# A change to a kernel

A Trainium2 kernel in raw Bass. Each change is traced through the code before it is run; then its result is given, and at the end why.

## The inputs

From the reference program:

~~~python
D_MODEL = 1024
BATCH = 1
SEQ = 256
DEPTH = 2
GRID_W = 64
CTX_LEN = 256
N_EVEN = (DEPTH + 1) // 2
N_ODD = DEPTH // 2
N_MOD = 6
A_HEAD_DIM = 64
A_WIDTH = D_MODEL // 2
A_HEADS = A_WIDTH // A_HEAD_DIM
DECAY_RANK = 64
ICLR_RANK = 64
GATE_RANK = 128
DECAY_SCALE = math.exp(-0.5)
GN_EPS = 64e-5
A_PROJ = 3 * A_WIDTH + 2 * DECAY_RANK + 2 * ICLR_RANK + GATE_RANK
A_SPLITS = (A_WIDTH, 2 * A_WIDTH, 3 * A_WIDTH,
            3 * A_WIDTH + DECAY_RANK, 3 * A_WIDTH + 2 * DECAY_RANK,
            3 * A_WIDTH + 2 * DECAY_RANK + ICLR_RANK, 3 * A_WIDTH + 2 * DECAY_RANK + 2 * ICLR_RANK)
B_WIDTH = D_MODEL // 2
B_BLOCK_DIM = 64
B_BLOCKS = B_WIDTH // B_BLOCK_DIM
CONV_W = 4
LRU_C = 8.0
EVEN_PROJ = A_PROJ + 2 * B_WIDTH
EVEN_MIX = A_WIDTH + B_WIDTH
C_QK_DIM = 64
C_V_DIM = 2 * C_QK_DIM
C_HEADS = D_MODEL // C_V_DIM
C_WIDTH = C_HEADS * C_V_DIM
Q_BLOCK = 128
ROPE_BASE = 10000.0
N_KEYS = 128
N_EXPERTS = N_KEYS * N_KEYS
PEER_HEADS = 8
PEER_QDIM = 256
~~~

The reference program's inputs, by name, type and shape:

~~~text
x: float32 [1, 256, 1024]
c: float32 [1, 1024]
ctx: float32 [1, 256, 1024]
c_ctx: float32 [1024]
w_mod: float32 [2, 1024, 6144]
b_mod: float32 [2, 6144]
even_w_in: float32 [1, 1024, 2944]
even_mu: float32 [1, 1920]
even_w_out: float32 [1, 1024, 1024]
rwkv_w0: float32 [1, 2, 512]
rwkv_w_up: float32 [1, 2, 64, 512]
rwkv_a0: float32 [1, 2, 512]
rwkv_a_up: float32 [1, 2, 64, 512]
rwkv_g_up: float32 [1, 128, 512]
rwkv_k_k: float32 [1, 512]
rwkv_k_a: float32 [1, 512]
rwkv_r_k: float32 [1, 8, 64]
rwkv_ln_w: float32 [1, 512]
rwkv_ln_b: float32 [1, 512]
lru_conv_w: float32 [1, 4, 512]
lru_conv_b: float32 [1, 512]
lru_wa: float32 [1, 2, 8, 64, 64]
lru_ba: float32 [1, 2, 512]
lru_wx: float32 [1, 2, 8, 64, 64]
lru_bx: float32 [1, 2, 512]
lru_lam: float32 [1, 2, 512]
attn_w_qkv: float32 [1, 1024, 3072]
attn_q_g: float32 [1, 64]
attn_k_g: float32 [1, 64]
attn_lam_q1: float32 [1, 64]
attn_lam_k1: float32 [1, 64]
attn_lam_q2: float32 [1, 64]
attn_lam_k2: float32 [1, 64]
attn_sub_g: float32 [1, 128]
attn_w_o: float32 [1, 1024, 1024]
peer_w_q: float32 [2, 1024, 2048]
peer_keys: float32 [2, 2, 128, 128]
peer_u: float32 [2, 16384, 1024]
peer_v: float32 [2, 16384, 1024]
~~~

## The kernel

This version passes the check below. Parts that the changes do not touch are left out, as marked.

~~~python
import math
from contextlib import ExitStack
import numpy as np
import concourse.bass as bass
from concourse import mybir
F32 = mybir.dt.float32
U32 = mybir.dt.uint32
ALU = mybir.AluOpType
ACT = mybir.ActivationFunctionType
AX = mybir.AxisListType.X
P = 128
D = 1024
KD = D // P
TILES = 4
TOK = TILES * P
SEG = TOK // 2
HEADS = 8
HD = 64
AW = HEADS * HD
PAIRS = AW // P
# ... lines 21 to 33 left out
LEVELS = 7
N_EXPERTS = 16384
TOPK = 16
# ... lines 37 to 40 left out
class Chain:
    def __init__(self, eng, sem):
        self.eng, self.sem, self.n = eng, sem, 0
    def __call__(self, ins):
        ins.then_inc(self.sem, 1)
        self.n = self.n + 1
        self.eng.wait_ge(self.sem, self.n)
class Phase:
# ... lines 49 to 54 left out
    def sb(self, name, shape, dt=F32):
        return self.stack.enter_context(self.nc.sbuf_tensor(f"{name}_{Phase.made}", shape, dt))
    def sems(self, *names):
        new = [self.nc.alloc_semaphore(f"{n}_{Phase.made}") for n in names]
        self.handles += new
        return new
    def __enter__(self):
        return self
    def __exit__(self, *why):
        if why[0] is None and self.handles:
            self.nc.clear_and_free_semaphores(self.handles)
            self.nc.all_engine_barrier()
        return self.stack.__exit__(*why)
def constants():
    i = np.arange(P)
    t, j = i[:, None], i[None, :]
    half = P // 2
    centre = [(t < half) * 1.0, (t >= half) * 1.0]
# ... lines 73 to 83 stand in the diff
    for axis, pos in enumerate((n // 64, n % 64)):
        ang = (pos[:, None].astype(np.float32) * inv[None].astype(np.float32)).astype(np.float64)
        tab[:, 0, axis] = np.cos(ang)[:, None]
        tab[:, 1, axis, 0], tab[:, 1, axis, 1] = -np.sin(ang), np.sin(ang)
    f = np.float32
    return {
        "c_ident": np.eye(P, dtype=f),
        "c_sel": (t % 32 == np.arange(2)[None]).astype(f),
        "c_tri": tri.astype(f),
        "c_ends": np.ascontiguousarray(ends.astype(f)),
        "c_seen": seen.astype(f),
        "c_level": lev,
        "c_blocks": ((t // HD) == (j // HD)).astype(f),
        "c_iota": np.tile(np.arange(TOPK, dtype=f), (P, 1)),
        "c_rope": np.ascontiguousarray(tab.reshape(2, P, 2, 64).transpose(1, 0, 2, 3)),
    }
def modulation(nc, a, ident, X, scol, sel, z, zT, wring, spare, modcol, load_next):
    HALVES, RING = 2 * FIRST_CHUNKS, MOD_RING
    TURN = 4
    with Phase(nc) as ph:
# ... lines 104 to 106 left out
        row = ph.sb("row", [2, 2 * D])
# ... lines 108 to 110 left out
        ps = ph.ps
        c_in, sel_in, b_in, scol_zero, scol_done, tanh_done, half_done, silu_done, part_mm, acc_done, sums_mm, row_done, col_mm, col_done = ph.sems(
            "c_in", "sel_in", "b_in", "scol_zero", "scol_done", "tanh_done", "half_done", "silu_done", "part_mm", "acc_done", "sums_mm", "row_done", "col_mm", "col_done")
        ss_done, mean_done, std_done, root_done, z_done, tr_mm, ev_done, zt_done = ph.sems(
            "ss_done", "mean_done", "std_done", "root_done", "z_done", "tr_mm", "ev_done", "zt_done")
        w_in = ph.sems(*[f"wmod0_in{i}" for i in range(RING)])
        x_in = ph.sems(*[f"x_in{t}" for t in range(TILES)])
        ident_in, = ph.sems("ident_in")
        with nc.Block() as block:
            @block.sync
            def _(sp):
                sp.dma_start(cin[:], a["cvec"]).then_inc(c_in, 16)
                for t in range(TILES):
                    sp.dma_start(X[:, t], a["x_tok"][t]).then_inc(x_in[t], 16)
# ... lines 125 to 136 left out
            def _(act):
                act.wait_ge(c_in, 16)
                nc.scalar.activation(ctanh[:], cin[:], ACT.Tanh, scale=0.5).then_inc(tanh_done, 1)
                for t in range(TILES):
                    act.wait_ge(x_in[t], 16)
                    nc.scalar.activation(z[:, t], X[:, t], ACT.Square, accum_out=ss[:, t:t + 1]).then_inc(ss_done, 1)
                act.wait_ge(mean_done, 1)
                nc.scalar.activation(ss[:], ss[:], ACT.Sqrt).then_inc(std_done, 1)
                def turned(gs):
                    for g in gs:
                        act.wait_ge(tr_mm, g + 1)
                        t, half = g // 2, 4 * (g % 2)
                        nc.scalar.activation(zT[:, half:half + 4, t * P:(t + 1) * P],
                                             ps[:, TURN + g % 4].rearrange("p (c t) -> p c t", c=4), ACT.Copy).then_inc(ev_done, 1)
                def copy_part(n):
# ... lines 152 to 154 left out
                    nc.scalar.activation(acc[:, n % 2], ps[:, n % 2], ACT.Copy).then_inc(acc_done, 1)
# ... lines 156 to 164 left out
            def _(dve):
# ... lines 166 to 178 left out
                for t in range(TILES):
                    nc.vector.tensor_scalar(z[:, t], X[:, t], ss[:, t:t + 1], None, ALU.mult).then_inc(z_done, 1)
                dve.wait_ge(b_in, 32)
                for n in range(FIRST_CHUNKS):
                    dve.wait_ge(sums_mm, n + 1)
                    cols = slice(n * 512, (n + 1) * 512)
# ... lines 185 to 256 left out
        nc.tensor.matmul(bank, ident, rhs, start=True, stop=True)
# ... lines 258 to 264 left out
def normalise(nc, ident, X, mod, modcol, zT, z, load_next):
    BANK = lambda k, seg: 4 * seg + k // 2
    with Phase(nc) as ph:
        ss = ph.sb("ss", [P, TILES])
        row = ph.sb("row", [2, 2 * D])
        ps = ph.ps
        row_in, ss_done, mean_done, std_done, root_done, z_done, tr_mm, col_mm, col_done = ph.sems(
            "row_in", "ss_done", "mean_done", "std_done", "root_done", "z_done", "tr_mm", "col_mm", "col_done")
        source = lambda k, seg: ps[:, BANK(k, seg), (k % 2) * SEG:(k % 2) * SEG + SEG]
        with nc.Block() as block:
# ... lines 275 to 279 left out
            def _(act):
                for t in range(2):
                    nc.scalar.activation(z[:, t], X[:, t], ACT.Square, accum_out=ss[:, t:t + 1]).then_inc(ss_done, 1)
# ... lines 283 to 289 left out
            def _(dve):
                for t in range(2, TILES):
                    nc.vector.tensor_tensor_reduce(z[:, t], X[:, t], X[:, t], 1.0, 0.0, ALU.mult, ALU.add, ss[:, t:t + 1]).then_inc(ss_done, 1)
# ... lines 293 to 297 left out
                for t in range(TILES):
                    nc.vector.tensor_scalar(z[:, t], X[:, t], ss[:, t:t + 1], None, ALU.mult).then_inc(z_done, 1)
# ... lines 300 to 307 left out
            def _(pe):
# ... lines 309 to 311 left out
                for t in range(TILES):
# ... lines 313 to 315 left out
                    for k in range(KD):
                        at = (k % 2) * SEG + (t % 2) * P
# ... lines 318 to 320 left out
def project_even(nc, a, ident, zT, paR, rkv, kk, low, xb, gateF, wmod, wmod_in, wring, w_in, gw, gcol, gate_in):
    RING, PADS, BANKS, SEGW = IN_RING, 3, 4, SEG + 4
# ... lines 323 to 326 left out
    with Phase(nc) as ph:
# ... lines 328 to 334 left out
        ps = ph.ps
        turn_mm, turned, ss_done, std_done = ph.sems("turn_mm", "turned", "ss_done", "std_done")
        c_in, mm_done, evac_done, pad_used, own, zero_done = ph.sems(
            "c_in", "mm_done", "evac_done", "pad_used", "prj_dve", "zero_done")
        with nc.Block() as block:
            @block.sync
            def _(sp):
                sp.dma_start(mu[:, 0], a["mu"]).then_inc(c_in, 16)
                sp.dma_start(cw[:], a["conv"]).then_inc(c_in, 16)
                sp.dma_start(k_k[:], a["rows"][:, 0]).then_inc(c_in, 16)
# ... lines 345 to 371 left out
            def _(act):
                act.wait_ge(zero_done, 1)
                for c in range(IN_CHUNKS):
                    act.wait_ge(mm_done, c + 1)
                    if c < PADDED:
                        if c >= PADS:
                            act.wait_ge(pad_used, c - PADS + 1)
                        bank = ps[:, c % BANKS].rearrange("p (s t) -> p s t", s=2)
                        nc.scalar.activation(pads[:, c % PADS, :, 2:2 + SEG], bank, ACT.Copy).then_inc(evac_done, 1)
# ... lines 381 to 383 left out
                    for g in TURNED.get(c, ()):
                        act.wait_ge(turn_mm, g + 1)
                        nc.scalar.activation(rkv[:, g % 3, g // 3], ps[:, 6 + g % 2], ACT.Copy).then_inc(turned, 1)
# ... lines 387 to 433 left out
def rglru(nc, a, xb, gateF, yT, mod, scol, sel, wmod, wmod_in, rows, row_out, gw, gcol, gate_in):
    with Phase(nc) as ph:
# ... lines 436 to 447 left out
        brow, row = rows[0:2], rows[32:34]
        ps = ph.ps
        scol_zero, scol_ready, part_mm, acc_done, sums_mm, row_done = ph.sems(
            "scol_zero", "scol_ready", "part_mm", "acc_done", "sums_mm", "row_done")
        b_in = ph.sems(*[f"brow_in{i}" for i in range(SLOTS)])
# ... lines 453 to 455 left out
        spx, spe, spl, gate_mm, th_done, la_done, a_done, v_done, m_done, ix_done, own = ph.sems(
            "sp_abs", "sp_exp", "sp_ln", "gate_mm", "th_done", "la_done", "a_done", "v_done",
            "m_done", "ix_done", "lru_dve")
        with nc.Block() as block:
# ... lines 460 to 509 left out
            def _(act):
# ... lines 511 to 521 left out
                def copy_part(n):
# ... lines 523 to 525 left out
                    nc.scalar.activation(acc[:, n % 2], ps[:, 4 + n % 2], ACT.Copy).then_inc(acc_done, 1)
# ... lines 527 to 602 left out
def rwkv_scan(nc, a, ident, low, rkv, kk, O, KT, rows_out):
    UNITS = [(0, 0), (1, 1), (0, 1), (1, 0), (0, 2), (1, 3), (0, 3), (1, 2)]
    NU = len(UNITS)
    seen_tile = {}
    for n, (_, t) in enumerate(UNITS):
        seen_tile.setdefault(t, n)
    with Phase(nc) as ph:
# ... lines 610 to 616 stand in the diff
        lr = ph.sb("lr", [P, 2, 2, TOK])
        lw = ph.sb("lw", [P, AW])
        na = ph.sb("na", [P, AW])
        t1 = ph.sb("t1", [P, AW])
        ex = ph.sb("ex", [P, 3, AW])
        qt = ph.sb("qt", [P, AW])
        rb = ph.sb("rb", [P, AW])
        qb = ph.sb("qb", [P, 2, HEADS, 2, HD])
        bn = ph.sb("bn", [P, 2, AW])
        kb = ph.sb("kb", [P, 2, AW])
        ends = ph.sb("ends", [P, 2, PAIRS, 2])
        qrF = ph.sb("qrF", [P, 2, PAIRS, 2, P])
        bF = ph.sb("bF", [P, 2, PAIRS, P])
# ... lines 630 to 647 stand in the diff
            "up_in", "c_in", "lr0_zero", "lr1_zero", "state_zero", "pre_done", "lora_mm", "lora_th", "lw_done", "na_done", "sums_mm", "exp_done", "ends_mm", "ends_done", "q_done", "rb_done",
            "bn_done", "kb_done", "qb_done", "tr_mm", "tr_done", "rwkv_pool", "rwkv_dve", "ae_mm", "bf_mm", "seen_done", "bv_mm", "bv_done",
            "init_done", "x_mm", "x_done", "tt_done", "tv_done", "y_mm", "y_done", "wu_mm", "wu_low", "wu_high", "r_mm", "r_done", "g_mm",
            "g_done", "s0_done", "s_mm", "s_done", "o_mm", "o_done")
        half = lambda h: slice(HD * (h % 2), HD * (h % 2) + HD)
        cols = lambda h: slice(HD * h, HD * h + HD)
# ... lines 654 to 659 stand in the diff
        BF_ORDER = (2, 3, 0, 1)
        wu_heads = lambda g: WU[:, :, g * AW // 2:(g + 1) * AW // 2].rearrange("p x (h d) -> p h x d", h=4)
        wu_bank = lambda g: ps[:, g].rearrange("p (h x d) -> p h x d", h=4, x=2)
        BV_AT, SUMS_AT, TURN_AT = 2, 3, {4: (0, 1), 5: (2,), 6: (3,)}
        with nc.Block() as block:
            @block.sync
            def _(sp):
                sp.dma_start(up[:], a["up"]).then_inc(up_in, 16)
                for dst, src in ((tri[:], a["c_tri"]), (k_a[:], a["rows"][:, 1]), (ends_w[:], a["c_ends"]), (seen[:], a["c_seen"]),
                                 (level[:], a["c_level"]), (blocks[:], a["c_blocks"])):
# ... lines 670 to 673 left out
            def _(pe):
# ... lines 675 to 686 left out
                def turn(n, part):
                    d, t = UNITS[n]
                    if 0 in part:
                        pe.wait_ge(exp_done, 3 * n + 3)
                        for p in range(PAIRS):
# ... lines 692 to 694 left out
                    for i in part:
# ... lines 696 to 701 left out
                        for p in range(PAIRS):
                            m = nc.tensor.transpose(ps[:, 6 + i % 2, p * P:(p + 1) * P], src[:, p * P:(p + 1) * P], ident[:])
                        m.then_inc(tr_mm, 1)
                def scores(n, side, banks, ready, pair):
                    for h in (2 * pair, 2 * pair + 1):
                        i = 2 * (h // 4) + h % 2
                        m = nc.tensor.matmul(ps[:, banks[i], place(h):place(h) + 256], side[half(h), n % 2, pair], qrF[half(h), n % 2, pair],
# ... lines 709 to 723 left out
                for n, (d, t) in enumerate(UNITS):
                    b = n % 2
                    NE = NE2[:, b]
# ... lines 727 to 741 left out
                    for lv in range(1, LEVELS):
                        for g in range(2):
                            if g == 1 and n + 1 < NU:
                                if lv == SUMS_AT:
                                    sums(n + 1)
                                if lv in TURN_AT:
                                    turn(n + 1, TURN_AT[lv])
                            pe.wait_ge(y_done, 2 * (LEVELS * n + lv - 1) + g + 1)
                            if lv == 1:
                                pe.wait_ge(seen_done, 8 * n + 4)
                            if lv == 2:
# ... lines 753 to 762 stand in the diff
                                m = nc.tensor.matmul(ps[:, 4, cols(h)], BF[:, h, 0], rkv[:, 2, t, cols(h)], start=True, stop=True)
                            m.then_inc(bv_mm, 1)
                        for g in range(2):
                            if lv == 1:
                                pe.wait_ge(seen_done, 8 * n + 5 + g)
                            pe.wait_ge(x_done, 2 * ((LEVELS - 1) * n + lv - 1) + g + 1)
                            if lv < LEVELS - 1:
                                pe.wait_ge(tv_done, 2 * ((LEVELS - 2) * n + lv - 1) + g + 1)
# ... lines 771 to 790 stand in the diff
                        nc.tensor.matmul(ps[:, 5, pc], kb[:, b, pc], rkv[:, 2, t, pc], start=(p == 0), stop=False, skip_group_check=True)
                    pe.wait_ge(wu_low, n + 1)
                    pe.wait_ge(wu_high, n + 1)
                    for h in range(HEADS):
                        m = nc.tensor.matmul(ps[half(h), 2, pair_at(h)], W[:, cols(h)], NE[:, h, 1], start=True, stop=True)
                    m.then_inc(r_mm, 1)
                    for p in range(PAIRS):
                        pc = slice(p * P, p * P + P)
                        nc.tensor.matmul(ps[:, 4, pc], W[:, pc], bn[:, b, pc], start=True, stop=True)
                        m = nc.tensor.matmul(ps[:, 5, pc], bn[:, b, pc], U[:, pc], start=False, stop=True, skip_group_check=True)
# ... lines 801 to 803 left out
                    for p in range(PAIRS):
                        if p == PAIRS // 2:
                            pe.wait_ge(g_done, 2 * n + 1)
                            for q in range(PAIRS):
# ... lines 808 to 810 left out
                        for h in two:
                            nc.tensor.matmul(ps[half(h), 1, pair_at(h)], rkv[:, 2, t, cols(h)], BF[:, h, 1], start=True, stop=False)
                        for h in two:
                            nc.tensor.matmul(ps[half(h), 1, pair_at(h)], U[:, cols(h)], NE[:, h, 1], start=False, stop=False)
                        for h in two:
                            m = nc.tensor.matmul(ps[half(h), 1, pair_at(h)], S0[half(h), p], RpF[half(h), p], start=False, stop=True)
                    m.then_inc(o_mm, 1)
            @block.scalar
            def _(act):
# ... lines 820 to 829 left out
                def sums(n):
# ... lines 831 to 833 left out
                    act.wait_ge(sub_done, n + 1)
# ... lines 835 to 837 left out
                def turn(n, part):
                    b = n % 2
                    if 0 in part:
                        act.wait_ge(ends_mm, n + 1)
                        nc.scalar.activation(ends[:, b], ps[:, 7, 0:2 * PAIRS].rearrange("p (a b) -> p a b", b=2), ACT.Exp).then_inc(ends_done, 1)
                    for i in part:
                        act.wait_ge(tr_mm, 4 * n + i + 1)
                        if i < 2:
                            nc.scalar.activation(qrF[:, b, :, i], ps[:, 6 + i].rearrange("p (a t) -> p a t", a=PAIRS), ACT.Copy).then_inc(tr_done, 1)
                            continue
                        nc.scalar.activation((bF, kF)[i - 2][:, b], ps[:, 4 + i].rearrange("p (a t) -> p a t", a=PAIRS),
                                             ACT.Copy).then_inc(tr_done, 1)
                act.wait_ge(lr0_zero, 1)
                act.wait_ge(lr1_zero, 1)
                for d in range(2):
                    rows = slice(HD * d, HD * d + HD)
                    nc.scalar.activation(lr[rows, 0, d], low[rows, WD], ACT.Tanh).then_inc(pre_done, 1)
                    nc.scalar.activation(lr[rows, 1, d], low[rows, AD], ACT.Copy).then_inc(pre_done, 1)
# ... lines 856 to 858 left out
                for n, (d, t) in enumerate(UNITS):
                    if n + 1 < NU:
                        lora(n + 1)
                    for lv in range(1, LEVELS):
                        for g in range(2):
                            if g == 1 and n + 1 < NU:
                                if lv == SUMS_AT:
                                    sums(n + 1)
                                if lv in TURN_AT:
# ... lines 868 to 879 stand in the diff
                    act.wait_ge(wu_mm, n + 1)
                    nc.scalar.activation(wu_heads(0), wu_bank(0), ACT.Copy).then_inc(wu_low, 1)
            @block.gpsimd
            def _(pool):
                step = Chain(pool, pool_own)
                tt = nc.gpsimd.tensor_tensor
                split = lambda x: x.rearrange("p (h d) -> p h d", h=HEADS)
                def prepare(n):
# ... lines 888 to 894 left out
                    if n == 0:
# ... lines 896 to 898 left out
                        tt(qb[:, b, :, 0], split(kk[:, t]), split(ex[:, 2]), ALU.mult).then_inc(qb_done, 1)
# ... lines 900 to 919 left out
                    tt(qb[:, b, :, 0], split(kk[:, t]), split(ex[:, 2]), ALU.mult).then_inc(qb_done, 1)
                    pool.wait_ge(kb_done, n + 1)
                step(nc.gpsimd.memset(lr[:, :, 0], 0.0))
                nc.gpsimd.memset(lr[HD:HD + 1, :, 0], 1.0).then_inc(lr0_zero, 1)
                pool.wait_ge(lr0_zero, 1)
# ... lines 925 to 934 stand in the diff
                        prepare(n + 1)
            @block.vector
            def _(dve):
                step = Chain(dve, dve_own)
                tt = nc.vector.tensor_tensor
# ... lines 940 to 949 left out
                def exclusive(n):
# ... lines 951 to 953 left out
                    tt(ex[:, 2], ps[:, 6], lw[:], ALU.subtract).then_inc(sub_done, 1)
# ... lines 955 to 960 left out
                def masked(dst, bank, n, i):
                    h = heads_of(i)[0]
                    nc.vector.tensor_tensor(dst[:, h:h + 3:2].rearrange("p h a t -> p h (a t)"),
                                            ps[:, bank].rearrange("p (h t) -> p h t", h=2),
                                            seen[:, UNITS[n][0]].unsqueeze(1).broadcast_to([P, 2, 2 * P]), ALU.mult).then_inc(seen_done, 1)
# ... lines 966 to 969 left out
                    dve.wait_ge(bf_mm, 4 * n + BF_ORDER.index(i) + 1)
                    masked(BF, BF_BANKS[i], n, i)
                for n, (d, t) in enumerate(UNITS):
                    b = n % 2
                    NE = NE2[:, b]
# ... lines 975 to 982 stand in the diff
                        dve.wait_ge(y_done, 2 * (LEVELS * n + lv - 1) + g + 1)
                        nc.vector.transpose(flat(TT, g), flat(T, g)).then_inc(tv_done, 1)
# ... lines 985 to 992 stand in the diff
                    if n == 0:
                        masked_ne(0, 0)
                        masked_ne(0, 1)
                    dve.wait_ge(init_done, n + 1)
                    first_level(0)
                    masked_ne(n, 2)
                    masked_ne(n, 3)
                    first_level(1)
# ... lines 1001 to 1022 stand in the diff
                    nc.vector.tensor_tensor(S0[:], S[:, d], mid, ALU.mult).then_inc(s0_done, 1)
                    dve.wait_ge(wu_mm, n + 1)
# ... lines 1025 to 1031 stand in the diff
                                                 blocks[:].unsqueeze(1).broadcast_to([P, PAIRS, P]), ALU.mult))
                    nc.vector.tensor_tensor(GT, GT, ident[:].unsqueeze(1).broadcast_to([P, PAIRS, P]), ALU.add).then_inc(g_done, 1)
                    for e in range(2):
                        rows = slice(HD * e, HD * e + HD)
                        ins = nc.vector.tensor_copy(H[rows], ps[rows, 5].rearrange("p (a e v) -> p a e v", a=PAIRS, e=2)[:, :, e])
                        if e == 0:
                            step(ins)
                    ins.then_inc(g_done, 1)
# ... lines 1040 to 1044 left out
                    step(nc.vector.tensor_tensor(S[:, d], ps[:, 0, 0:PAIRS * HD].rearrange("p (a v) -> p a v", a=PAIRS), H, ALU.add))
# ... lines 1046 to 1052 left out
def rwkv_finish(nc, a, ident, low, rkv, O, KT, yT, mod, scol, sel):
    with Phase(nc) as ph:
        rows = ph.sb("rows", [P, 2, AW])
# ... lines 1056 to 1068 left out
        wmod_in = ph.sems(*[f"wnext_in{i}" for i in range(HALVES)])
        scol_zero, scol_ready, o_read, part_mm, acc_done, rsum_mm, rsum_done, row_done, b_in, rows_out, row_own = ph.sems(
            "scol_zero", "scol_ready", "o_read", "part_mm", "acc_done", "rsum_mm", "rsum_done", "row_done", "b_in", "rows_out", "row_own")
        ps = ph.ps
        shift_in, sq_done, sum_done, gt_done = ph.sems("shift_in", "sq_done", "sum_done", "gt_done")
        c_in, th_done, sg_done, o_mm, g_mm, var_done, std_done, rk_done, bonus_done, tr_mm, ev_done, own, pool_own = ph.sems(
# ... lines 1075 to 1078 left out
        wide = lambda x: stat(x).unsqueeze(2).broadcast_to([P, TILES * HEADS, HD])
        row = lambda i: rows[:, i].unsqueeze(1).broadcast_to([P, TILES, AW])
        with nc.Block() as block:
            @block.sync
            def _(sp):
                sp.dma_start(rows[:], a["rows"][:, 2:4]).then_inc(c_in, 16)
# ... lines 1085 to 1088 left out
                sp.dma_start(shift[:], a["rows"][0, 4].rearrange("(c p) -> p c", p=P), allow_slow_non_contiguous=True).then_inc(shift_in, 16)
# ... lines 1090 to 1095 left out
            def _(act):
                nc.scalar.activation(sg[:], low[:, GD], ACT.Tanh, scale=0.5).then_inc(th_done, 1)
                act.wait_ge(o_read, 1)
                nc.scalar.activation(sq[:], O[:], ACT.Square).then_inc(sq_done, 1)
                for c in range(4):
                    act.wait_ge(g_mm, c + 1)
                    nc.scalar.activation(gT[:, c], ps[:, c], ACT.Copy).then_inc(gt_done, 1)
                act.wait_ge(var_done, 1)
                nc.scalar.activation(st[:], st[:], ACT.Sqrt).then_inc(std_done, 1)
                for n in range(FIRST_CHUNKS):
# ... lines 1106 to 1108 left out
                    nc.scalar.activation(acc[:, n % 2], ps[:, 4 + n % 2], ACT.Copy).then_inc(acc_done, 1)
                    act.wait_ge(rsum_mm, n + 1)
                    nc.scalar.activation(row_[:, n], ps[0:2, 6 + n % 2], ACT.Copy).then_inc(rsum_done, 1)
# ... lines 1112 to 1126 left out
            def _(dve):
# ... lines 1128 to 1150 left out
                for c in range(4):
                    cols = slice(c * P, (c + 1) * P)
                    tt(O[:, :, cols], O[:, :, cols], KT[:, :, cols], ALU.add).then_inc(sum_done, 1)
# ... lines 1154 to 1188 left out
def out_and_experts(nc, a, layer, ident, tiles, weight, yT, X, mod):
    RING, DIAGS, AHEAD = 8, 4, 2
    NT = len(tiles)
    N = NT * P
# ... lines 1193 to 1202 left out
    HALF = P // 2
# ... lines 1204 to 1206 left out
    with Phase(nc) as ph:
# ... lines 1208 to 1217 left out
        eyes = ph.sb("eyes", [P, HALF])
        hcur = ph.sb("hcur", [P, D])
        gate = ph.sb("gate", [P, 2, D])
        sums = ph.sb("sums", [P, D])
# ... lines 1222 to 1229 left out
        at = ph.sb("at", [P, 2, TOPK], U32)
# ... lines 1231 to 1246 left out
        ps = ph.ps
        q_mm, q_done, s_mm, s_done = ph.sems("q_mm", "q_done", "s_mm", "s_done")
        k_in, wf_in, wq0_in, wq1_in, g2_in = ph.sems("k_in", "wf_in", "wq0_in", "wq1_in", "g2_in")
        g1_in, bc_in = ph.sems("g1_first", "g1_second"), ph.sems("bc_first", "bc_second")
        wq_in = (wq0_in, wq1_in)
        w_in = ph.sems(*[f"wout_in{k}" for k in range(KD)])
        proj_mm, ps_read, x_done, ss_done, mean_done, std_done, h_done, tr_mm, ev_done, table_done, out_own = ph.sems(
            "proj_mm", "ps_read", "x_done", "ss_done", "mean_done", "std_done", "h_done", "tr_mm", "ev_done", "table_done", "out_own")
        (c_in, routed, max_done, exp_done, dot_done, gelu_done, diag_done, mm_done, out_done, h_ready, added, route_own, unit_own,
         tile_own, pad_done) = ph.sems(
            "c_in", "routed", "max_done", "exp_done", "dot_done", "gelu_done", "diag_done", "mm_done", "out_done", "h_ready", "added",
            "route_own", "unit_own", "tile_own", "pad_done")
        row_in = ph.sems(*[f"row_in{i}" for i in range(RING)])
        eyes_done, = ph.sems("eyes_done")
        with nc.Block() as block:
            @block.sync
            def _(sp):
# ... lines 1264 to 1276 left out
                sp.wait_ge(x_done, NT)
# ... lines 1278 to 1296 left out
            def _(act):
                by_head = scores[:, 0:HEADS * NT].rearrange("p (t h) s n -> p t h s n", h=HEADS)
                def copy_query(slot, m, t0):
# ... lines 1300 to 1302 left out
                    nc.scalar.activation(qT[:, m, t0 * P:N], q_bank(m)[:, t0 * P:N], ACT.Copy).then_inc(q_done, 1)
                def copy_scores(slot, m, t0):
                    act.wait_ge(s_mm, slot * 2 + m + 1)
                    head = slot - HEADS if t0 else slot
                    nc.scalar.activation(by_head[:, t0:NT, bass.ds(head, 1), m],
                                         s_bank(m)[:, t0 * P:N].rearrange("p (t h n) -> p t h n", t=NT - t0, h=1),
                                         ACT.Copy).then_inc(s_done, 1)
# ... lines 1310 to 1320 left out
                def next_h(i):
                    nc.scalar.activation(hcur[:].unsqueeze(1), h[:, bass.ds(i, 1)], ACT.Copy).then_inc(h_ready, 1)
                def tile_end(i, last=False):
# ... lines 1324 to 1332 left out
                    nc.scalar.activation(sums[lower, 512:D], ps[upper, 1], ACT.Copy).then_inc(out_done, 1)
                def root(i):
                    act.wait_ge(x_done, i + 1)
                    nc.scalar.activation(h[:, i], X[:, tiles[i]], ACT.Square, accum_out=ss[:, i:i + 1]).then_inc(ss_done, 1)
                    act.wait_ge(mean_done, i + 1)
                    nc.scalar.activation(ss[:, i:i + 1], ss[:, i:i + 1], ACT.Sqrt).then_inc(std_done, 1)
                def turned(i):
                    for g in range(2):
                        act.wait_ge(tr_mm, 2 * i + g + 1)
                        nc.scalar.activation(hT[:, 4 * g:4 * g + 4, i * P:(i + 1) * P],
                                             ps[:, 2 + g].rearrange("p (c t) -> p c t", c=4), ACT.Copy).then_inc(ev_done, 1)
# ... lines 1344 to 1347 left out
                for head in range(AHEAD):
                    act.wait_ge(q_mm, 2 * head + 2)
                    nc.scalar.activation(qT[:, :, head * P:(head + 1) * P], ps[:, head, 0:2 * P].rearrange("p (m t) -> p m t", m=2),
                                         ACT.Copy).then_inc(q_done, 2)
                    act.wait_ge(s_mm, 2 * head + 2)
                    nc.scalar.activation((sc[:], scores[:, 1])[head], ps[:, 2 + head, 0:2 * P].rearrange("p (m n) -> p m n", m=2),
                                         ACT.Copy).then_inc(s_done, 2)
# ... lines 1355 to 1389 left out
            def _(pe):
                def query(slot, m, t0, lo, hi):
# ... lines 1392 to 1394 left out
                    cols = slice(t0 * P, N)
# ... lines 1396 to 1494 left out
            def _(dve):
# ... lines 1496 to 1548 left out
                tt(eyes[:], ident[:, upper], ident[:, lower], ALU.add).then_inc(eyes_done, 1)
                dve.wait_ge(eyes_done, 1)
                def out(i):
# ... lines 1552 to 1554 left out
                    for c in range(2):
                        cols = slice(512 * c, 512 * c + 512)
                        tt(h[:, i, cols], ps[:, PROJ_BANK(i) + c], gate[:, seg_of(i), cols], ALU.mult).then_inc(ps_read, 1)
                    dve.wait_ge(ps_read, 2 * i + 2)
                    tt(X[:, t], X[:, t], h[:, i], ALU.add).then_inc(x_done, 1)
# ... lines 1560 to 1579 left out
                def unit(i, n, scored=None):
                    dve.sem_clear(route_own)
                    step = Chain(dve, route_own)
                    nc.vector.tensor_copy(wcur[:].unsqueeze(1), weights[:, bass.ds(n, 1)]).then_inc(unit_own, 1)
# ... lines 1584 to 1599 left out
                def add(i):
# ... lines 1601 to 1606 left out
                    tt(X[:, tiles[i]], X[:, tiles[i]], sums[:], ALU.add).then_inc(added, 1)
# ... lines 1608 to 1616 left out
def attention_qkv(nc, a, zT, qk, v, wring, w_in, scol, mod_acc):
# ... lines 1618 to 1622 left out
    with Phase(nc) as ph:
# ... lines 1624 to 1629 left out
        wmod_in = ph.sems(*[f"wlate_in{i}" for i in range(LATE_RING)])
        half_done, = ph.sems("half_done")
        ps = ph.ps
        c_in, mm_done, ev_done, mean_done, std_done, own = ph.sems("c_in", "mm_done", "ev_done", "mean_done", "std_done", "qkv_dve")
        last_of = {c: max(i for i, p in enumerate(parts) if p[0] == c) for c in range(6)}
        with nc.Block() as block:
# ... lines 1636 to 1660 left out
            def _(act):
                for i, (c, t) in enumerate(parts):
                    half = slice(512 * (c % 2), 512 * (c % 2) + 512)
                    dst = v[:, t, half] if c >= 4 else qk[:, 2 + t, half] if c >= 2 else qk[:, t - 2, half]
                    act.wait_ge(mm_done, i + 1)
                    nc.scalar.activation(dst, ps[:, i % 8], ACT.Copy).then_inc(ev_done, 1)
# ... lines 1667 to 1716 left out
def attention(nc, a, ident, qk, v, oT, mod, mod_acc):
# ... lines 1718 to 1720 left out
    with Phase(nc) as ph:
# ... lines 1722 to 1741 left out
        one_done, = ph.sems("one_done")
        ps = ph.ps
        ones_done, late_mm, late_done, lb_in, late_out = ph.sems("ones_done", "late_mm", "late_done", "lb_in", "late_out")
        c_in, ls_done, lam_exp, tr_mm, tr_done, s_mm, max_done, exp_done, a_done, at_mm, at_done, pv_mm, sq_done, o_done, var_done, std_done, on_done, ot_mm, ot_done, own = ph.sems(
# ... lines 1746 to 1749 left out
        with nc.Block() as block:
# ... lines 1751 to 1761 left out
            def _(pe):
                def scores(u):
# ... lines 1764 to 1766 left out
                    for m in range(2):
                        rows = slice(HD * m, HD * m + HD)
# ... lines 1769 to 1815 left out
            def _(act):
                act.wait_ge(ls_done, 1)
                nc.scalar.activation(ls[:], ls[:], ACT.Exp).then_inc(lam_exp, 1)
                for g in range(12):
                    act.wait_ge(tr_mm, g + 1)
                    dst = qT[:, 2 * g:2 * g + 2].rearrange("p h t -> p (h t)") if g < 4 else kT[:, g - 4]
                    nc.scalar.activation(dst, ps[:, g % 6], ACT.Copy).then_inc(tr_done, 1)
# ... lines 1823 to 1835 left out
                for u in range(NU):
# ... lines 1837 to 1843 left out
                    nc.scalar.activation(aT[:, u % 2].rearrange("p k t -> p (k t)"), ps[:, TURN], ACT.Copy).then_inc(at_done, 1)
# ... lines 1845 to 1847 left out
                for g in range(4):
                    act.wait_ge(ot_mm, g + 1)
                    half = 4 * (g % 2)
# ... lines 1851 to 1903 left out
def build(nc, a, out):
    mod = nc.dram_tensor("modulation_rows", [2, 2, 6 * D], F32, kind="Internal").ap()
    with ExitStack() as ctx:
        def sb(stack, name, shape):
            return stack.enter_context(nc.sbuf_tensor(name, shape, F32))
        ident = sb(ctx, "ident", [P, P])
        X = sb(ctx, "X", [P, TILES, D])
# ... lines 1911 to 1915 left out
        with ExitStack() as layer:
            yT = sb(layer, "yT", [P, KD, TOK])
            with ExitStack() as mixer:
                low = sb(mixer, "low", [P, 3, TOK])
# ... lines 1920 to 1976 left out
def arrays(v):
    c = np.ascontiguousarray
    chunks = lambda w, n: c(w.reshape(KD, P, w.shape[-1] // n, n).transpose(2, 1, 0, 3))
    rows = lambda w: c(w.reshape(KD, P, D).transpose(1, 0, 2))
# ... lines 1981 to 1983 left out
    for g, w in enumerate((v["lru_wa"][0], v["lru_wx"][0])):
        for b in range(8):
            at = (b % 2) * HD
# ... lines 1987 to 2018 left out
def kernel(**inputs):
# ... lines 2020 to 2022 left out
    ins = arrays({k: np.asarray(x) for k, x in inputs.items()})
# ... lines 2024 to 2028 left out
~~~

## The check

Each version is built for the chip and then run in the instruction-level simulator with its race detector on. The run must end, and the outputs must be finite and agree with the reference within bounds. A version can fail by a data race, a semaphore race, a deadlock, NaN or inf, wrong values, a read of memory that it has not written, or a refusal by the build. The simulator fills memory that was never written with NaN and refuses most reads of bytes that still belong to an earlier tile.

## Change 1, to the kernel above

~~~diff
--- before.py
+++ after.py
@@ -73,11 +73,12 @@
     tri = np.stack([(t <= j) * 1.0 - centre[0], (t >= j) * 1.0 - centre[1]], 1)
     ends = np.stack([np.stack([centre[0], centre[1]], 1)[:, :, 0], np.stack([centre[1], centre[0]], 1)[:, :, 0]], 1)
     seen = np.stack([np.concatenate([t < j, t <= j], 1), np.concatenate([t > j, t >= j], 1)], 1)
-    lev = np.zeros((P, 2, LEVELS, P), np.uint32)
-    for n in range(LEVELS):
+    lev = np.zeros((P, 2, LEVELS - 1, half), np.uint32)
+    for n in range(LEVELS - 1):
         b = 1 << n
         low = ((t // (2 * b)) == (j // (2 * b))) & ((t // b) % 2 == 1) & ((j // b) % 2 == 0)
-        lev[:, 0, n], lev[:, 1, n] = low, low.T
+        for d, mask in enumerate((low, low.T)):
+            lev[:half, d, n], lev[half:, d, n] = mask[:half, :half], mask[half:, half:]
     inv = ROPE_BASE ** (-np.arange(16) / 16.0)
     n = np.arange(SEG)
     tab = np.zeros((SEG, 2, 2, 2, 16), np.float32)
@@ -610,7 +611,8 @@
         tri = ph.sb("tri", [P, 2, P])
         ends_w = ph.sb("ends_w", [P, 2, 2])
         seen = ph.sb("seen", [P, 2, 2 * P])
-        level = ph.sb("level", [P, 2, LEVELS, P], U32)
+        level = ph.sb("level", [P, 2, LEVELS - 1, HD], U32)
+        eyes = ph.sb("eyes", [P, HD])
         blocks = ph.sb("blocks", [P, P])
         k_a = ph.sb("k_a", [P, AW])
         up = ph.sb("up", [P, 2, 2, AW])
@@ -630,18 +632,19 @@
         kF = ph.sb("kF", [P, 2, PAIRS, P])
         NE2 = ph.sb("NE", [P, 2, HEADS, 2, P])
         BF = ph.sb("BF", [P, HEADS, 2, P])
-        T = ph.sb("T", [P, HEADS, P])
-        TT = ph.sb("TT", [P, HEADS, P])
-        X = ph.sb("X", [P, HEADS, P])
+        T = ph.sb("T", [P, HEADS, HD])
+        TT = ph.sb("TT", [P, HEADS, HD])
+        TTo = ph.sb("TTo", [P, HEADS, HD])
+        X = ph.sb("X", [P, HEADS, HD])
         WU = ph.sb("WU", [P, 2, AW])
         W, U = WU[:, 0], WU[:, 1]
-        RpF = X
+        RpF = X[:].rearrange("p (a b) t -> p a (b t)", b=2)
         GT = low[:, WD].rearrange("p (a t) -> p a t", a=PAIRS)
         H = low[:, AD, 0:PAIRS * HD].rearrange("p (a v) -> p a v", a=PAIRS)
         S = ph.sb("S", [P, 2, PAIRS, HD])
         S0 = ph.sb("S0", [P, PAIRS, HD])
         ps = ph.ps
-        sub_done, = ph.sems("sub_done")
+        sub_done, eyes_done = ph.sems("sub_done", "eyes_done")
         (up_in, c_in, lr0_zero, lr1_zero, state_zero, pre_done, lora_mm, lora_th, lw_done, na_done, sums_mm, exp_done, ends_mm, ends_done, q_done, rb_done, bn_done, kb_done, qb_done,
          tr_mm, tr_done, pool_own, dve_own, ae_mm, bf_mm, seen_done, bv_mm, bv_done, init_done, x_mm, x_done, tt_done, tv_done, y_mm, y_done,
          wu_mm, wu_low, wu_high, r_mm, r_done, g_mm, g_done, s0_done, s_mm, s_done, o_mm, o_done) = ph.sems(
@@ -654,6 +657,9 @@
         pair_at = lambda h: slice(P * (h // 2), P * (h // 2) + P)
         heads_of = lambda i: (4 * (i // 2) + i % 2, 4 * (i // 2) + i % 2 + 2)
         from_, into = (slice(0, HD), slice(HD, P)), (slice(HD, P), slice(0, HD))
+        blocks_of = (slice(0, HD), slice(HD, P))
+        in_bank = lambda h: slice(HD * (h % 4), HD * (h % 4) + HD)
+        bank_heads = lambda bank: ps[:, bank, 0:4 * HD].rearrange("p (h t) -> p h t", h=4)
         place = lambda h: (h % 4) // 2 * 256
         AE_BANKS, BF_BANKS = (6, 7, 4, 5), (0, 1, 2, 3)
         x_bank = lambda lv, g: (4 if lv == 1 else 0) + g
@@ -753,10 +759,11 @@
                                 pe.wait_ge(seen_done, 8 * n + 7 + g)
                             for h in range(4 * g, 4 * g + 4):
                                 if lv == LEVELS - 1:
-                                    m = nc.tensor.matmul(ps[into[d], g, cols(h)], NE[from_[d], h, 0, into[d]], T[from_[d], h, from_[d]],
+                                    m = nc.tensor.matmul(ps[into[d], g, in_bank(h)], NE[from_[d], h, 0, into[d]], T[from_[d], h],
                                                          start=True, stop=True)
-                                else:
-                                    m = nc.tensor.matmul(ps[:, x_bank(lv, g), (h % 4) * P:(h % 4) * P + P], NE[:, h, 0], T[:, h], start=True, stop=True)
+                                    continue
+                                for rows in blocks_of:
+                                    m = nc.tensor.matmul(ps[rows, x_bank(lv, g), in_bank(h)], NE[rows, h, 0, rows], T[rows, h], start=True, stop=True)
                             m.then_inc(x_mm, 1)
                         if lv == BV_AT:
                             for h in range(HEADS):
@@ -771,20 +778,30 @@
                             else:
                                 pe.wait_ge(tt_done, 2 * n + g + 1)
                             for h in range(4 * g, 4 * g + 4):
-                                if lv < LEVELS - 1:
-                                    m = nc.tensor.matmul(ps[:, 2 + g, (h % 4) * P:(h % 4) * P + P], TT[:, h], X[:, h], start=True, stop=True)
-                                else:
-                                    m = nc.tensor.matmul(ps[from_[d], 2 + g, cols(h)], X[into[d], h, 0:HD], TT[into[d], h, into[d]],
-                                                         start=True, stop=True)
+                                if lv == LEVELS - 1:
+                                    m = nc.tensor.matmul(ps[from_[d], 2 + g, in_bank(h)], X[into[d], h], TT[into[d], h], start=True, stop=True)
+                                    continue
+                                for rows in blocks_of:
+                                    m = nc.tensor.matmul(ps[rows, 2 + g, in_bank(h)], TT[rows, h], X[rows, h], start=True, stop=True)
                             m.then_inc(y_mm, 1)
                     if n + 1 < NU:
                         scores_ae(n + 1, 0)
                         scores_ae(n + 1, 1)
                     pe.wait_ge(y_done, 2 * LEVELS * (n + 1))
                     pe.wait_ge(qb_done, n + 1)
+                    wu_at = lambda h: slice((h % 4) * P, (h % 4) * P + P)
+                    right = lambda rows, h: qb[rows, b, h].rearrange("p x d -> p (x d)")
+                    def across(h):
+                        return nc.tensor.matmul(ps[into[d], h // 4, wu_at(h)], TTo[from_[d], h], right(from_[d], h),
+                                                start=False, stop=True, skip_group_check=True)
                     for h in range(HEADS):
-                        m = nc.tensor.matmul(ps[:, h // 4, (h % 4) * P:(h % 4) * P + P], TT[:, h],
-                                             qb[:, b, h].rearrange("p x d -> p (x d)"), start=True, stop=True)
+                        nc.tensor.matmul(ps[into[d], h // 4, wu_at(h)], TT[into[d], h], right(into[d], h),
+                                         start=(h % 4 == 0), stop=False, skip_group_check=True)
+                        nc.tensor.matmul(ps[from_[d], h // 4, wu_at(h)], TT[from_[d], h], right(from_[d], h), start=True, stop=True)
+                        if h >= 4:
+                            across(h - 4)
+                    for h in range(4, HEADS):
+                        m = across(h)
                     m.then_inc(wu_mm, 1)
                     for p in range(PAIRS):
                         pc = slice(p * P, p * P + P)
@@ -868,12 +885,9 @@
                                     turn(n + 1, TURN_AT[lv])
                             act.wait_ge(x_mm, 2 * ((LEVELS - 1) * n + lv - 1) + g + 1)
                             if lv < LEVELS - 1:
-                                nc.scalar.activation(X[:, 4 * g:4 * g + 4], ps[:, x_bank(lv, g)].rearrange("p (h t) -> p h t", h=4),
-                                                     ACT.Copy).then_inc(x_done, 1)
+                                nc.scalar.activation(X[:, 4 * g:4 * g + 4], bank_heads(x_bank(lv, g)), ACT.Copy).then_inc(x_done, 1)
                             else:
-                                nc.scalar.activation(X[into[d], 4 * g:4 * g + 4, 0:HD],
-                                                     ps[into[d], g, 4 * HD * g:4 * HD * g + 4 * HD].rearrange("p (h t) -> p h t", h=4),
-                                                     ACT.Copy).then_inc(x_done, 1)
+                                nc.scalar.activation(X[into[d], 4 * g:4 * g + 4], bank_heads(g)[into[d]], ACT.Copy).then_inc(x_done, 1)
                         if lv == BV_AT:
                             act.wait_ge(bv_mm, n + 1)
                             nc.scalar.activation(qb[:, n % 2, :, 1], ps[:, 4].rearrange("p (h d) -> p h d", h=HEADS), ACT.Copy).then_inc(bv_done, 1)
@@ -925,10 +939,12 @@
                 nc.gpsimd.memset(S[:], 0.0).then_inc(state_zero, 1)
                 pool.wait_ge(state_zero, 1)
                 pool.wait_ge(c_in, 16 * 6)
+                tt(eyes[:], ident[:, 0:HD], ident[:, HD:P], ALU.add).then_inc(eyes_done, 1)
+                pool.wait_ge(eyes_done, 1)
                 for n in range(NU):
                     if n >= 1:
                         pool.wait_ge(wu_mm, n)
-                    nc.gpsimd.tensor_copy(TT[:], ident[:].unsqueeze(1).broadcast_to([P, HEADS, P])).then_inc(init_done, 1)
+                    nc.gpsimd.tensor_copy(TT[:], eyes[:].unsqueeze(1).broadcast_to([P, HEADS, HD])).then_inc(init_done, 1)
                     if n == 0:
                         prepare(0)
                     if n + 1 < NU:
@@ -975,8 +991,12 @@
                     flat = lambda x, g: x[:, 4 * g:4 * g + 4].rearrange("p h t -> p (h t)")
                     def first_level(g):
                         dve.wait_ge(seen_done, 8 * n + 2 * g + 2)
-                        nc.vector.copy_predicated(TT[:, 4 * g:4 * g + 4], level[:, 1 - d, 0].unsqueeze(1).broadcast_to([P, 4, P]),
-                                                  NE[:, 4 * g:4 * g + 4, 0]).then_inc(tv_done, 1)
+                        for rows in blocks_of:
+                            ins = nc.vector.copy_predicated(TT[rows, 4 * g:4 * g + 4], level[rows, 1 - d, 0].unsqueeze(1).broadcast_to([HD, 4, HD]),
+                                                            NE[rows, 4 * g:4 * g + 4, 0, rows])
+                            if rows is blocks_of[0]:
+                                step(ins)
+                        ins.then_inc(tv_done, 1)
                         dve.wait_ge(tv_done, 2 * (LEVELS - 2) * n + g + 1)
                         nc.vector.transpose(flat(T, g), flat(TT, g)).then_inc(y_done, 1)
                     def turn_blocks(lv, g):
@@ -985,8 +1005,9 @@
                     def turn_off_blocks(g):
                         dve.wait_ge(y_done, 2 * (LEVELS * n + LEVELS - 2) + g + 1)
                         for lo in (0, HD):
-                            r, c = (slice(lo + HD // 2, lo + HD), slice(lo, lo + HD // 2))[::1 - 2 * d]
-                            ins = nc.vector.transpose(TT[c, 4 * g:4 * g + 4, r], T[r, 4 * g:4 * g + 4, c])
+                            at = lambda x: slice(lo + x.start, lo + x.stop)
+                            r, c = (slice(HD // 2, HD), slice(0, HD // 2))[::1 - 2 * d]
+                            ins = nc.vector.transpose(TT[at(c), 4 * g:4 * g + 4, r], T[at(r), 4 * g:4 * g + 4, c])
                             if lo == 0:
                                 step(ins)
                         ins.then_inc(tt_done, 1)
@@ -1001,22 +1022,20 @@
                     for i in BF_ORDER:
                         masked_bf(n, i)
                     for lv in range(1, LEVELS):
-                        mask = level[:, d, lv].unsqueeze(1).broadcast_to([P, 4, P])
+                        mask = level[:, d, min(lv, LEVELS - 2)].unsqueeze(1).broadcast_to([P, 4, HD])
                         if lv == SUMS_AT and n + 1 < NU:
                             exclusive(n + 1)
                         for g in range(2):
                             hs = slice(4 * g, 4 * g + 4)
                             dve.wait_ge(y_mm, 2 * ((LEVELS - 1) * n + lv - 1) + g + 1)
                             if lv < LEVELS - 1:
-                                nc.vector.copy_predicated(T[:, hs], mask, ps[:, 2 + g].rearrange("p (h t) -> p h t", h=4)).then_inc(y_done, 1)
+                                nc.vector.copy_predicated(T[:, hs], mask, bank_heads(2 + g)).then_inc(y_done, 1)
                                 if lv + 1 < LEVELS - 1:
                                     turn_blocks(lv + 1, g)
                                 else:
                                     turn_off_blocks(g)
                             else:
-                                nc.vector.tensor_copy(TT[from_[d], hs, into[d]],
-                                                      ps[from_[d], 2 + g, 4 * HD * g:4 * HD * g + 4 * HD].rearrange("p (h t) -> p h t", h=4)
-                                                      ).then_inc(y_done, 1)
+                                nc.vector.tensor_copy(TTo[from_[d], hs], bank_heads(2 + g)[from_[d]]).then_inc(y_done, 1)
                     mid = ends[:, b, :, 0:1].broadcast_to([P, PAIRS, HD])
                     tail = ends[:, b, :, 1:2].broadcast_to([P, PAIRS, HD])
                     dve.wait_ge(ends_done, n + 1)
@@ -1025,7 +1044,7 @@
                     nc.vector.tensor_copy(wu_heads(1), wu_bank(1)).then_inc(wu_high, 1)
                     dve.wait_ge(r_mm, n + 1)
                     dve.wait_ge(x_done, 2 * (LEVELS - 1) * (n + 1))
-                    nc.vector.tensor_tensor(RpF[:, 0:PAIRS], ps[:, 2].rearrange("p (a t) -> p a t", a=PAIRS),
+                    nc.vector.tensor_tensor(RpF, ps[:, 2].rearrange("p (a t) -> p a t", a=PAIRS),
                                             qrF[:, b, :, 1], ALU.add).then_inc(r_done, 1)
                     dve.wait_ge(g_mm, n + 1)
                     step(nc.vector.tensor_tensor(GT, ps[:, 4].rearrange("p (a t) -> p a t", a=PAIRS),
~~~

### Trace

1. Hunks in order.
- `constants`: `c_level` becomes [128, 2, 6, 64], holding the two diagonal 64-blocks of each mask.
- Buffers: `level` shrinks, `eyes` [128, 64] is new, `T`, `TT`, `X` become [128, 8, 64], `TTo` is new, `RpF` is a view of all of `X`, and semaphore `eyes_done` is new.
- Helpers `blocks_of`, `in_bank`, `bank_heads`.
- PE x products: two half-partition matmuls per head, banks `x_bank`, columns 64*(h%4).
- PE y products: the same, banks 2+g. PE wu: three matmuls per head in banks 0 and 1.
- ACT copies of x into `X`.
- Pool builds `eyes` and initialises `TT`.
- DVE `first_level`, `turn_off_blocks`, masked copies, the `TTo` copy and the `RpF` add.

2. Masks. Does any level lose ones outside the kept blocks? Level n pairs blocks of b = 2^n. For n = 5, 2b = 64, so every one lies inside a diagonal 64-block. `lev[:half, d, n], lev[half:, d, n]` keeps both. Level 6 (b = 64) is dropped, and lv = 6 never uses its mask: `min(lv, LEVELS - 2)` gives 5, in range, and the branch is an unmasked copy. `level` and the array agree in shape. The lines that declare DRAM inputs are left out.

3. `eyes`. Pool writes `tt(eyes[:], ident[:, 0:HD], ident[:, HD:P], ALU.add).then_inc(eyes_done, 1)`, then waits for 1 before broadcasting to [128, 8, 64]. Partition 70 gets a one at local column 6, which is right. `ident` comes into the phase and the old `TT` copy on Pool already read it at this point. The wait also orders the broadcast copy's read of `eyes` after the add. All operands are SBUF.

4. `first_level`. For rows 0:64 and 64:128, `TT[rows, 4g:4g+4]`, the broadcast mask and `NE[rows, 4g:4g+4, 0, rows]` are all [64, 4, 64] and start in one quadrant. Could `tv_done` fire with the first half unfinished? The first half goes through `step(ins)`, which waits on `dve_own`; only the second increments `tv_done`. Counts per unit: 2 here plus 2 each from `turn_blocks` for lv 2 to 5, so 10 = 2*(LEVELS-2). The wait `2 * (LEVELS - 2) * n + g + 1` is 1 and 2 for n = 0, and 71 and 72 for n = 7. `step` is a running count, so extra steps keep it consistent.

5. Block transposes. `flat(T, g)` is now [128, 256]. The transpose works in 32x32 blocks and 64-wide heads keep them aligned. In `turn_off_blocks` for d = 0, lo = 64: r = 32:64, c = 0:32, so `TT[64:96, heads, 32:64]` receives the transpose of `T[96:128, heads, 0:32]`. That is partition base lo and local columns, as the packed layout needs. For d = 1 the reversed slice swaps them. The two halves are separated by `step`, and `tt_done` rises once per g.

6. x and y, lv 1 to 5. Old products were full but masked to diagonal 64-blocks, and `T` was block diagonal. Now `NE[rows, h, 0, rows]` against `T[rows, h]` yields exactly that block at `ps[rows, bank, 64*(h%4)]`. Both halves are written, so ACT's `bank_heads` read of 128 partitions, columns 0:256, meets only written data. Two matmuls in one bank land in different quadrants. The `start=True` of a later head clears bits only; the Trainium skill's PSUM page says data stays, and no x or y head accumulates.

7. x and y, lv 6. x writes `ps[into[d], g, in_bank(h)]` and ACT reads `bank_heads(g)[into[d]]`: same rows and columns. y computes X[into]^T TT[into], rows from_, columns into, which is the transpose of the off-diagonal inverse. DVE copies that to `TTo[from_[d], hs]`. Complete `TT[into]` needs the off-blocks, and PE waits `tt_done` 2n+g+1 in that branch. `m.then_inc` after the `continue` sits outside the head loop, so counts hold.

8. wu algebra. Output rows into need TT[into]^T right(into) plus TTo[from_]^T right(from_); rows from_ need only TT[from_]. The three calls do this, each with lhsT and rhs on the same 64 partitions. Is `TTo` complete? PE waits `y_done` 14(n+1); per unit the increments are 2 from `first_level` and 12 from lv 1 to 6, the last two being the `TTo` copies. `across` reads only rows just written for this d.

9. wu accumulation bits. Bank 0, d = 0: h = 0 on rows 64:128 has start=True, clearing the bank's bits in those quadrants, stale x bits included. h = 1, 2, 3 start False onto clear bits, so they overwrite and set. The from_ matmuls use start=True on rows 0:64, other quadrants, so they do not clear the open sums. `across(0)` comes only after h = 4, when no further start touches bank 0 on rows 64:128; it adds. Bank 1 opens at h = 4 and its `across` calls follow h = 7. No sum is cleared midway, closed by the quadrant rule on the PSUM page.

10. Could two row tiles collide in one bank and quadrant? Between the into matmul of h = 3 and `across(0)` lie from(3), into(4), from(4). For bank 1, between into(7) and `across(4)` lie from(7) and `across(3)`, both occupying the from_ row group that `across(4)` needs. Matmuls start and complete in program order, so into(7) has ended before from(7) has, and `across(4)` must follow from(7) and `across(3)` through the same rows.

11. wu hand-off. `wu_mm` rides on `across(7)`, the last. ACT reads bank 0 and DVE bank 1 after it. Banks 0 and 1 held lv-6 x; ACT's reads finished, since PE waited `x_done` before y. Pool reinitialises `TT` after `wu_mm` n, which follows every reader of unit n-1. DVE rewrites `TTo` only after `y_mm` of the next lv 6, later in PE order than `across`.

12. `RpF` now covers heads 4 to 7 of `X` as well. Is the g = 1 half still read when DVE writes it? The last readers are lv-6 y matmuls, earlier on PE than `r_mm`, for which DVE waits; ACT's writes close with `x_done` 12(n+1). At n+1 ACT overwrites `X` after `x_mm`, which PE issues after its o matmuls. The view maps [8, 64] to [4, 128] contiguously, and `RpF[half(h), p]` remains [64, 128].

13. Space falls: `T`, `TT` and `X` lose 2 KiB each and `level` 4 KiB, against 2 KiB plus 256 bytes added.

14. Forecast: no fault was found on the printed lines. The riskiest new access is the `across` accumulation in banks 0 and 1; it closes by `start=(h % 4 == 0)` on the into half with `across(h - 4)` delayed until the bank's last start. What remains uncertain is the left-out lines and the group check. A pass is expected.

Verdict before the run: it passes the check (chance of passing: 88 in 100).

### Result

The version failed with a data race.

~~~text
PsumBankConflict: PSUM bank conflict (core 0): PE WRITE(psum_4) and the earlier PE WRITE(psum_4) both use PSUM bank 0, partitions 64-95, and nothing orders them: the earlier instruction is PE instruction #675 and engine PE is only synchronized with PE instructions through #664. PSUM collision: two Tensor Engine matmuls from different row tiles (stationary operands at SBUF partitions 64 and 0, tiling mode 64x64) write the same PSUM bank quadrant (partitions 64-127 and 64-127) without ordering. The PE array runs different row tiles of one tiling mode concurrently; on trn2 this is NRT error 1004 (PSUM_COLLISION) at 4 or more fp32 columns per matmul and silently wrong sums at 1-2 columns.
Prior Instruction I-1807 :  PE Matmult out=[dt.float32@psum_4_set+262528:[[4096, 64], [1, 128]]] in=[dt.float32@qb_4_set+131456:[[2048, 64], [1, 128]], dt.float32@TT_4_set+32960:[[512, 64], [1, 64]]] start_tensor_calc=False stop_tensor_calc=False tile_size=(64, 64) tile_position=(64, 64) 
Current Instruction I-1811 :  PE Matmult out=[dt.float32@psum_4_set+262144:[[4096, 64], [1, 128]]] in=[dt.float32@qb_4_set:[[2048, 64], [1, 128]], dt.float32@TTo_4_set:[[512, 64], [1, 64]]] start_tensor_calc=False stop_tensor_calc=True tile_size=(64, 64) tile_position=(0, 64) 
~~~

## Trying a fix

The message sets I-1807, tile position (64, 64), against I-1811, tile position (0, 64). The first output offset is 384 above the second, three heads of 128 columns: I-1807 is `TT[into[d], h]` for h = 3, and I-1811 is `across(0)` reading `TTo`. Both write bank 0, partitions 64-127, with d = 0. The change split the wu contraction into two row tiles aimed at one output half. Step 10 took program order as enough, but different row tiles run concurrently and need explicit ordering. `across(4)` after into(7) repeats this in bank 1, and d = 1 mirrors it. A completion semaphore on into(3) and into(7), waited on by PE before each bank's first `across`, supplies the order and keeps the packed layout. Level-6 x and y are already separated from their banks' earlier writes by `x_done` and `y_done`.

~~~diff
--- before.py
+++ after.py
@@ -645,5 +645,5 @@
         S0 = ph.sb("S0", [P, PAIRS, HD])
         ps = ph.ps
-        sub_done, eyes_done = ph.sems("sub_done", "eyes_done")
+        sub_done, eyes_done, into_mm = ph.sems("sub_done", "eyes_done", "into_mm")
         (up_in, c_in, lr0_zero, lr1_zero, state_zero, pre_done, lora_mm, lora_th, lw_done, na_done, sums_mm, exp_done, ends_mm, ends_done, q_done, rb_done, bn_done, kb_done, qb_done,
          tr_mm, tr_done, pool_own, dve_own, ae_mm, bf_mm, seen_done, bv_mm, bv_done, init_done, x_mm, x_done, tt_done, tv_done, y_mm, y_done,
@@ -796,9 +796,14 @@
                                                 start=False, stop=True, skip_group_check=True)
                     for h in range(HEADS):
-                        nc.tensor.matmul(ps[into[d], h // 4, wu_at(h)], TT[into[d], h], right(into[d], h),
-                                         start=(h % 4 == 0), stop=False, skip_group_check=True)
+                        m = nc.tensor.matmul(ps[into[d], h // 4, wu_at(h)], TT[into[d], h], right(into[d], h),
+                                             start=(h % 4 == 0), stop=False, skip_group_check=True)
+                        if h % 4 == 3:
+                            m.then_inc(into_mm, 1)
                         nc.tensor.matmul(ps[from_[d], h // 4, wu_at(h)], TT[from_[d], h], right(from_[d], h), start=True, stop=True)
+                        if h == 4:
+                            pe.wait_ge(into_mm, 2 * n + 1)
                         if h >= 4:
                             across(h - 4)
+                    pe.wait_ge(into_mm, 2 * n + 2)
                     for h in range(4, HEADS):
                         m = across(h)
~~~

Each unit raises `into_mm` twice. The wait for 2n+1 follows into(3) and precedes into(7); the wait for 2n+2 follows into(7). Both counted increments are already issued, so PE cannot block itself, and no later increment races with a wait. Every `across` then starts after its bank's last into matmul. The cost is one more semaphore. The remaining risk is a fault later in the unit, hidden by this one, such as numeric disagreement or an ordering in left-out lines. Chance of passing: 88 in 100.

The patched version passed the check.

The run confirms that the two row tiles are now ordered in banks 0 and 1; the patched version was not run on a chip, and neither wait was tested alone. The patch cures the fault and keeps the packed layout and all three wu calls. It gives up overlap: PE holds `across(0)` and the matmuls behind it until into(3) completes, and `across(4)` until into(7) does.

## Why change 1 failed

The rule is on the Trainium skill's PSUM page: two matmuls from different row tiles may not write the same PSUM bank and quadrant at the same time, and software must order them. Before the change, one matmul per head with `TT[:, h]` spanned all 128 rows, so the wu block had a single row tile.

Chip harm is unclear. The page measures error 1004 for such pairs when they overlap, but three matmuls stand between this pair, and no run shows whether it overlaps on silicon.

The trace in hindsight. Step 10 went wrong. It asked the right question and listed the right neighbours, then closed on "Matmuls start and complete in program order" plus an inferred wait on the shared row group. The Trainium skill's TensorE page does state that order, yet the same page shows matmuls of different row groups running concurrently, about 4 ns apart in start. Ordered completion does not exclude overlapping writes. Nor does a shared row group make a matmul wait for its predecessor's writes: the page has one matmul's drain overlap the next one's fill.

In the printed block of the failing version the last waits, `y_done` and `qb_done`, stand before the head loop, and nothing waits between the into matmuls and `across`. That was visible before the run. The patched version puts its two `into_mm` waits exactly there.

Step 14 rightly named `across` the riskiest access, but carried the error on by closing it with accumulation flags and issue order, neither of which keeps the two row tiles' writes apart.

To carry over. When matmuls from different row tiles of one tiling mode write one PSUM bank and quadrant, as when a full matmul is split by contraction rows, check that TensorE waits for the earlier one's completion before it issues the later one. This holds for different columns too: the reported pair writes the columns of heads 3 and 0. Program order on TensorE does not serve.
